# A change to a kernel

A Trainium2 kernel in raw Bass. Each change is traced through the code before it is run; then its result is given, and at the end why.

## The inputs

From the reference program:

~~~python
D_MODEL = 1024
BATCH = 1
SEQ = 256
DEPTH = 4
GRID_W = 64
CTX_LEN = 256
N_MIXERS = 3
EPS = 1e-6
NEG_INF = -1e30
ROPE_BASE = 10000.0
ADA_STD = 0.02
A_HEADS = 16
A_KV_HEADS = 4
A_HEAD_DIM = 64
A_WINDOW = 128
A_BLOCK = 128
A_WIDTH = A_HEADS * A_HEAD_DIM
A_KV_WIDTH = A_KV_HEADS * A_HEAD_DIM
A_IN = 2 * A_WIDTH + 2 * A_KV_WIDTH
B_HEADS = 8
B_NOPE = 128
B_ROPE = 64
B_VDIM = 128
B_Q_RANK = 256
B_KV_RANK = 128
B_BLOCK = 128
B_WIDTH = B_HEADS * B_VDIM
B_IN = B_Q_RANK + B_KV_RANK + B_ROPE + B_WIDTH
C_HEADS = 4
C_QK_DIM = 128
C_V_DIM = 256
C_QK_WIDTH = C_HEADS * C_QK_DIM
C_WIDTH = C_HEADS * C_V_DIM
C_CONV = 5
C_CHUNK = 128
C_IN = 2 * C_QK_WIDTH + 3 * C_WIDTH + 4 * C_HEADS
F_BIAS = 3.0
DEPTH_2 = 1
HEAD_DIM = 64
NSA_HEADS = 8
NSA_KV_GROUPS = 2
SWA_HEADS = 8
SWA_KV_GROUPS = 2
FOX_HEADS = 8
MIX_WIDTH = 8 * HEAD_DIM
N_BRANCH = 3
Q_BLOCK = 128
CMP_LEN = 32
CMP_STRIDE = 16
CMP_HIDDEN = 256
SLC_LEN = 64
SLC_TOPK = 8
NSA_WINDOW = 256
SWA_WINDOW = 128
def setup_inputs(seed=0):
    out = dict(first_inputs(seed))
    for name, value in second_inputs(seed + 1).items():
        if name != "x":
            out[name + "_2"] = value
    return out
def setup_inputs(seed=0):
    import zlib
    import numpy as np
    out = dict(_drawn_inputs(seed))
    spreads = {}
    factors = {'l0_sink': 8.0,
     'l1_g_qa': 3.462,
     'l3_sink': 8.0,
     'norm_mix_2': 3.319,
     'qk_gain_2': 5.247,
     'cmp_pos_2': 4.487,
     'sinks_2': 22.164,
     'conv_b_2': 6.197,
     'norm_ffn_2': 4.503}
    for name, (base, spread) in spreads.items():
        noise = np.random.default_rng([zlib.crc32(name.encode()), seed]).standard_normal(out[name].shape)
        drawn = base * np.exp(spread * noise) if base else spread * noise
        out[name] = jnp.asarray(drawn.astype(out[name].dtype))
    for name, factor in factors.items():
        out[name] = (out[name] * factor).astype(out[name].dtype)
    return out
~~~

## The kernel

This version passes the check below. Parts that the changes do not touch are left out, as marked.

~~~python
from contextlib import ExitStack
import numpy as np
import concourse.bass as bass
from concourse import mybir
F32 = mybir.dt.float32
ALU = mybir.AluOpType
ACT = mybir.ActivationFunctionType
AX_X = mybir.AxisListType.X
P = 128
D = 1024
DC = D // P
SEQ = 256
# ... lines 13 to 18 stand in the diff
ROWS = 3
SLOTS = 8
PADS = 7
HEAD_LAG = 9
TURN_LAG, OUT_LAG = 2, 3
# ... lines 24 to 32 left out
BUCKETS = 32
MERGED = 3
EARLY = 4
EPS = 1e-6
NEG = -1e30
# ... lines 38 to 47 stand in the diff
    blocks = []
    blocks += [(f"0 ada {i}", BLOCK) for i in range(EARLY)]
    for layer, kind in enumerate(KINDS):
        if kind == "window":
            late = ("ada 4", "ada 5") if layer == 0 else ()
            blocks += [(f"{layer} {n}", BLOCK) for n in late + ("q0", "q1", "kv", "z0")]
            blocks += [(f"{layer + (what == 'ada')} {what}{'' if what == 'z' else ' '}{i}", BLOCK) for what, i in BESIDE_BLOCKS[layer]]
# ... lines 55 to 58 left out
        else:
            blocks += [(f"{layer} gates", DC * 16)]
            blocks += [(f"{layer} {n}", BLOCK) for n in ("qk0", "qk1", "v0", "v1", "o0", "o1", "z0", "z1")]
        if kind != "window":
            blocks += [(f"{layer + 1} ada {i}", BLOCK) for i in range(EARLY)]
        blocks += [(f"{layer} out0", BLOCK), (f"{layer} out1", BLOCK)]
        if layer + 1 < len(KINDS):
            blocks += [(f"{layer + 1} ada {i}", BLOCK) for i in range(EARLY, 6)]
    blocks += [(f"s p{i}", BLOCK) for i in range(7)]
    blocks += [("s small", DC * 32), ("s cmp_k", BLOCK), ("s cmp_v", BLOCK), ("s m0", BLOCK), ("s cmp_w2", 4 * DIM2)]
# ... lines 69 to 80 left out
def group_stages():
    va = lambda n: ("va" * n)[:n]
    out = []
    for layer, kind in enumerate(KINDS):
        last = layer == len(KINDS) - 1
        q_tiles = LT if last else TILES
        if layer == 0:
            out += [("0 ada", "v" * 2 * EARLY)]
        out += [(f"{layer} hT", va(DC))]
        gate = (f"{layer} gate", ("a" if kind == "mlstm" else "v") * (2 if last else 4))
        if kind == "window":
            out += [("0 ada gate", "v" * 4)] if layer == 0 else []
            out += [(f"{layer} qkv", "".join("v" if what in ("q rope", "k rope") else "a" for what, _ in WINDOW_QKV)), gate]
            out += [(f"{layer} z0", "v")]
            for what, i, _ in BESIDE[layer]:
                out += [(f"{layer} z{i}", "v")] if what == "z" else [(f"{layer + 1} ada{2 * i}", "v"), (f"{layer + 1} ada{2 * i + 1}", "v")]
# ... lines 97 to 104 left out
        if kind != "window":
            out += [(f"{layer + 1} ada{i}", "v") for i in range(2 * EARLY)]
        out += [(f"{layer} oT", va(DC)), (f"{layer} y", "v" * 2 * q_tiles)]
        if not last:
            out += [(f"{layer + 1} ada gate", "v" * 4)]
# ... lines 110 to 121 left out
BESIDE_STAGES = [f"{_l + (_w == 'ada')} {_w}{_j}" for _l, _steps in BESIDE.items() for _w, _i, _ in _steps
                 for _j in ((_i,) if _w == "z" else (2 * _i, 2 * _i + 1))] + ["s m"]
BANK_OF, BEFORE, _holder = [], [], {}
for _stage, (_first, _n) in STAGES.items():
    for _g in range(_first, _first + _n):
        _last = BANK_OF[-1] if BANK_OF else -1
        BANK_OF.append((_last + 1) % (2 if _stage in BESIDE_STAGES else BANKS))
        BEFORE.append(_holder.get(BANK_OF[-1]))
        _holder[BANK_OF[-1]] = _g
# ... lines 131 to 149 left out
def build(nc, dram, out):
    with ExitStack() as ctx:
        def sbuf(name, shape):
            return ctx.enter_context(nc.sbuf_tensor(name, shape, F32))
        sems = {}
        def flag(name):
            if name not in sems:
                sems[name] = ctx.enter_context(nc.semaphore(name.replace(" ", "_")))
# ... lines 158 to 164 stand in the diff
        probs = sbuf("probs", [P, ROWS, HALF + 4])
# ... lines 166 to 172 stand in the diff
        power = sbuf("power", [P, 80])
        gates = sbuf("gates_sb", [P, TILES, 16])
        logf = sbuf("logf", [P, TILES, 8])
        gsum = sbuf("gsum", [P, TILES, 8])
        negf = sbuf("negf", [P, TILES, 8])
        table = sbuf("table_sb", [BUCKETS, 16])
        half_gain = sbuf("half_gain", [P, 16])
# ... lines 180 to 192 left out
        qk_tanh = probs[:, :, 0:HALF]
# ... lines 194 to 198 left out
        hT2 = HT[:, 0:2048].rearrange("p (c t) -> p c t", c=DC)
# ... lines 200 to 227 left out
        small = probs.rearrange("p b n -> p (b n)")
        cscore = small[:, 0:240].rearrange("p (t h n) -> p t h n", t=LT, h=HEADS2)
        cbias = small[:, 240:480].rearrange("p (t h n) -> p t h n", t=LT, h=HEADS2)
        cstat = small[:, 480:512].rearrange("p (t s h) -> p t s h", t=LT, s=2)
        gates2 = gates.rearrange("p t n -> p (t n)").rearrange("p (t n) -> p t n", t=LT)
        pcT = spare[0:N_CMP, 1024:2048].rearrange("p (h t) -> p h t", h=HEADS2)
        negc_rows = XN[0:8, 0:2048].rearrange("p (r t) -> p r t", r=8)
# ... lines 235 to 241 stand in the diff
        o_bank = [bank[2], bank[7]]
        ff_banks = [bank[3], bank[4], bank[5], bank[6]]
        scratch = nc.dram_tensor("rev_scratch", (16, 384), F32, kind="Internal").ap()
        made, saved_v, saved_a = flag("made"), flag("saved_by_vector"), flag("saved_by_scalar")
# ... lines 246 to 261 left out
        def rows(t):
            return slice(t * P, (t + 1) * P)
        attention = {}
        for layer in (0, 3):
            units = []
            for half, t in [(half, t) for half in range(2) for t in range(LT if layer == 3 else TILES)]:
                lat = t < LT
                keys = slice(0, 2 * SEQ) if lat else slice(SEQ, 2 * SEQ)
                for h in range(A_HEADS // 2 * half, A_HEADS // 2 * (half + 1)):
                    kv, c = h // 4, 4 * (h // 8) + h % 4
                    at = slice(64 * (kv % 2), 64 * (kv % 2) + 64)
                    cols = slice(A_DIM * h, A_DIM * (h + 1))
                    units.append(dict(
                        scores=[(qT[at, c, rows(t)], kT[at, kv // 2, keys])],
# ... lines 276 to 281 left out
        for t in range(TILES):
            lat = t < LT
            keys = slice(0, 2 * SEQ) if lat else slice(SEQ, 2 * SEQ)
            for h in range(B_HEADS):
                at, cols = slice(64 * (h % 2), 64 * (h % 2) + 64), slice(B_V * h, B_V * (h + 1))
                units.append(dict(
                    scores=[(qT[:, h, rows(t)], kT[:, h, keys]), (q_rope[at, h // 2, rows(t)], k_rope[at, keys])],
# ... lines 289 to 294 left out
        for t in range(LT):
            n = P * (t + 1)
            at_keys = lambda m: m[:, SEQ - n:SEQ]
            for kind in ("selected", "window", "sliding", "forget"):
                for h in range(HEADS2):
                    g = h // 4
                    if kind == "forget":
                        at, qc, kchunk, k0 = slice(64 * (h % 2), 64 * (h % 2) + 64), 8 + h // 2, 12 + h // 2, 512 + 64 * h
                    else:
                        at, qc = slice(64 * g, 64 * g + 64), h % 4 + (4 if kind == "sliding" else 0)
# ... lines 305 to 307 left out
                    scores = [(qkT[at, qc, rows(t)], qkT[at, kchunk, 0:n])]
                    if kind == "forget":
                        scores.append((ones[0:8, :], negc_rows[:, h, 0:n]))
# ... lines 311 to 339 left out
        for layer, kind in enumerate(KINDS):
# ... lines 341 to 350 left out
                    roots[f"{NEXT[layer]} pre {t - 1}"] = (t - 1, t, D)
        roots["s qk"], roots["s kc"] = (0, 76, DIM2), (76, 77, DIM2)
        for t in range(LT):
            roots[f"s ffn {t}"] = (t, t + 1, D)
# ... lines 355 to 361 stand in the diff
            if i >= 2 * EARLY:
                return STAGES[f"{layer} ada gate"][0] + i - 2 * EARLY
            return STAGES[f"{layer} ada{i}"][0] if layer else STAGES["0 ada"][0] + FIRST_ORDER.index(i)
        def z_group(layer, i):
            return STAGES[f"{layer} z{i}"][0] if KINDS[layer] == "window" else STAGES[f"{layer} z"][0] + i
        merge_beside, merge_saves, rest = {}, {}, DC * (12 - MERGED)
        for p in range(rest):
            step = (len(attention["2"]) - 2) * p // rest
            merge_beside.setdefault(step, []).append((MERGED + p // DC, p % DC))
            if p % DC == DC - 1:
                merge_saves[step + 1] = MERGED + p // DC
        def beside(layer):
            products, turns, tanhs, z_saves, ada_saves, step = {}, {}, {}, {}, {}, 0
            for what, i, per_step in BESIDE[layer]:
                for at in range(0, DC, per_step):
                    products[step] = (what, i, range(at, at + per_step))
                    step += 1
                if what == "z":
                    tanhs[step], z_saves[step + 1] = i, i
                else:
                    ada_saves[step], turns[step + 1], ada_saves[step + 2] = 2 * i, i, 2 * i + 1
                    step += 1
            return products, turns, tanhs, z_saves, ada_saves
        z_before, y_before, total = {}, {}, 0
        for layer in range(len(KINDS)):
            z_before[layer] = y_before[layer] = total
            total += 2 * (LT if layer == 3 else TILES)
        def rank_gain(i):
            return vcol("g_qa")[:, i:i + 1] if i < 2 else vcol("g_kva")
# ... lines 391 to 397 left out
        def turned_pair(gain):
            return lambda i, ps: [(hT2[:, 4 * (i % 2) + j, rows(i // 2)], ps[:, rows(j)],
# ... lines 400 to 408 left out
        def _(pe):
            mm = nc.tensor.matmul
            def begin(g):
                assert g == groups_begun[0], (g, groups_begun, [n for n, (b, k) in STAGES.items() if b <= g < b + k])
                groups_begun[0] += 1
                if BEFORE[g] is not None:
                    by_v, by_a = saved_counts(BEFORE[g] + 1)
                    if owner(BEFORE[g], "v"):
                        pe.wait_ge(saved_v, by_v)
                    else:
                        pe.wait_ge(saved_a, by_a)
                return bank[BANK_OF[g]]
# ... lines 421 to 424 left out
            def project(g, pairs, out=None, stop_inc=True):
                ps = begin(g)
                dst = ps[0:pairs[0][0].shape[1], 0:pairs[0][1].shape[1]]
                for k, (a, b) in enumerate(pairs):
                    last = mm(dst, a, b, start=(k == 0), stop=(k == len(pairs) - 1))
                return last.then_inc(made, 1)
            def weights_done():
                block_free_at.append(groups_begun[0])
            def turn_group(g, sources):
                ps = begin(g)
                at = 0
                for src in sources:
                    k, m = src.shape
                    last = nc.tensor.transpose(ps[0:m, at:at + k], src, ident[0:k, 0:k])
                    at += k
                last.then_inc(made, 1)
            def by_chunk(w, width, a, b):
                return lambda k: w[:, k * width + a:k * width + b]
            def token_major(groups, name, src, tiles, chunks=DC, width=HALF, a=0, b=HALF):
                w = by_chunk(weights(name), width, a, b)
                for g, t in zip(groups, tiles):
                    last = project(g, [(src[:, k, rows(t)], w(k)) for k in range(chunks)])
                return last
            def feature_major(groups, w, src, firsts, width=HALF, chunks=DC, n=2 * SEQ):
# ... lines 449 to 451 left out
            def modulation_products(layer, i, chunks):
                g = modulation_group(layer, 2 * i)
                if chunks[0] == 0:
                    begin(g)
                w = ring[:, 0, :] if (layer, i) == (0, 0) else weights(f"{layer} ada {i}")
# ... lines 457 to 471 stand in the diff
                    modulation_turn(layer + 1, turns[i])
                if i in products:
                    what, j, chunks = products[i]
                    if what == "z":
# ... lines 476 to 481 left out
            def z_products(layer, tiles, i, chunks):
                g = z_group(layer, i)
                if chunks[0] == 0:
                    begin(g)
                w = weights(f"{layer} z{i // tiles}")
                for k in chunks:
                    last = mm(bank[BANK_OF[g]][:, :], hT[:, k, rows(i % tiles)], w[:, k * HALF:(k + 1) * HALF],
                              start=(k == 0), stop=(k == DC - 1))
                if chunks[-1] == DC - 1:
                    last.then_inc(made, 1)
                    if i % tiles == tiles - 1:
                        weights_done()
            def merge_products(j, g, chunks):
                if chunks[0] == 0:
                    begin(g)
                w = weights(f"s m{j // 2}")
                for k in chunks:
                    last = mm(bank[BANK_OF[g]][:, :], hT2[:, k, rows(j % 2)], w[:, k * HALF:(k + 1) * HALF],
                              start=(k == 0), stop=(k == DC - 1))
                if chunks[-1] == DC - 1:
                    last.then_inc(made, 1)
                    if j % 2:
                        weights_done()
            def merge_group(j):
                merge_products(j, STAGES[f"s m{j}"][0], range(DC))
            def modulation_blocks(layer, which):
                for i in which:
                    modulation_products(layer, i, range(DC))
                    modulation_turn(layer, i)
            def gate_groups(layer):
                for i, g in enumerate(groups_of(f"{layer} gate")):
                    pe.wait_ge(flag("diagonals"), sum(2 if l == 3 else 4 for l in range(layer)) + i + 1)
                    project(g, [(ones, diag[:, i // 2, i % 2, :])])
            def turn_x(stage, value, tiles):
                pe.wait_ge(flag("normed"), value)
                for c, g in enumerate(groups_of(stage)):
                    turn_group(g, [xn[:, t, rows(c)] for t in range(tiles)])
                wait_saved(pe, stage)
            def turn_pair(stage, before):
                for i, g in enumerate(groups_of(stage)):
                    pe.wait_ge(flag("normed"), before + i // 2 + 1)
                    turn_group(g, [xn[:, i // 2, rows(4 * (i % 2) + j)] for j in range(4)])
                wait_saved(pe, stage)
            def rope_groups(stage, raw_stage, sources):
                wait_saved(pe, raw_stage)
                for g, src in zip(groups_of(stage), sources):
                    project(g, [(turn, src)])
            def attend(key):
                units, u0 = attention[key], first_unit[key]
                n, groups_before = len(units), groups_begun[0]
                def scores(i):
# ... lines 533 to 535 left out
                    for k, (a, b) in enumerate(q["scores"]):
                        last = mm(score_bank[u % 2][:, 0:q["n"]], a, b, start=(k == 0), stop=(k == len(q["scores"]) - 1))
                    last.then_inc(scores_made, 1)
                def turn_rows(i):
# ... lines 540 to 543 left out
                    for s in range(q["n"] // P):
                        last = nc.tensor.transpose(turned_bank[u % 2][:, rows(s)], probs[:, u % ROWS, rows(s)], ident)
                    last.then_inc(turned_made, 1)
                def outputs(i):
# ... lines 548 to 552 left out
                    for s, val in enumerate(q["values"]):
                        last = mm(o_bank[u % 2][:, 0:w], probs_t[:, u % 2, rows(s)], val,
# ... lines 555 to 574 left out
            def mlstm():
                n, groups_before = len(decay), groups_begun[0]
                def scores(i):
                    q, pair = decay[i], i // 2
                    if pair >= 2:
                        pe.wait_ge(d_prod, 2 * pair - 2)
                    first = q["first"]
                    mm(score_bank[pair % 2][:, 0:2 * SEQ - first], qT[:, q["h"], rows(q["t"])],
                       qT[:, 4 + q["h"], first:2 * SEQ], start=True, stop=True).then_inc(d_scores, 1)
                def turn_rows(i):
# ... lines 585 to 588 left out
                    for j, s in enumerate(q["seen"]):
                        at = P * s - q["a"]
                        last = nc.tensor.transpose(turned_bank[i % 2][:, rows(j)], probs[:, i % ROWS, at:at + P], ident)
                    last.then_inc(d_turned, 1)
                def outputs(i):
# ... lines 594 to 597 left out
                    for j, s in enumerate(q["seen"]):
                        last = mm(o_bank[i % 2][:, 0:C_V], probs_t[:, i % 2, rows(j)], v[:, s, C_V * q["h"]:C_V * (q["h"] + 1)],
# ... lines 600 to 612 left out
            def output_projection(layer, tiles):
                for c, g in enumerate(groups_of(f"{layer} oT")):
                    if KINDS[layer] == "mlstm":
                        pe.wait_ge(flag("heads_normed"), C_HEADS * (TILES - 1) + c * P // C_V + 1)
                    turn_group(g, [o[:, t, rows(c)] for t in range(tiles)])
# ... lines 618 to 627 left out
            pe.wait_ge(flag("cond_ready"), 1)
# ... lines 629 to 635 left out
            for layer, kind in enumerate(KINDS):
# ... lines 637 to 686 left out
                else:
# ... lines 688 to 712 left out
                    last.then_inc(made, 1)
# ... lines 714 to 733 left out
            project(g, [(w[:, 32 * k:32 * k + 32], hT2[:, k, :]) for k in range(DC)])
            weights_done()
            pe.wait_ge(saved_v, V_UPTO[g + 1])
            turn_group(g + 1, [small_logits[:, rows(t)] for t in range(LT)])
            for i, g in enumerate(groups_of("s zT")):
                c0 = 1024 if i == 0 else 384
                turn_group(g, [vv[:, t, c0:c0 + P] for t in range(LT)])
            pe.wait_ge(flag("hot_in"), 16)
            for t, g in enumerate(groups_of("s biasc")):
                ps = begin(g)
                for j in range(N_CMP):
                    last = mm(ps[:, 8 * j:8 * j + 8], cmp_hot[:, j, rows(t)], table[:, 0:8], start=True, stop=True)
                last.then_inc(made, 1)
# ... lines 747 to 754 left out
            for i, g in enumerate(groups_of("s hidT")):
                turn_group(g, [hid[:, i, rows(k)] for k in range(2)])
            merge_group(1)
            wait_saved(pe, "s hidT")
            ps = begin(STAGES["s cmp"][0])
            w = weights("s cmp_w2")[:, 0:4 * DIM2].rearrange("p (w k d) -> p w k d", w=2, k=2)
            for k in range(2):
                mm(ps[0:30, 0:DIM2], hidT[:, 0, k, :], w[:, 0, k, :], start=(k == 0), stop=(k == 1))
            for g in range(2):
                for k in range(2):
                    last = mm(ps[0:N_CMP, DIM2 * (g + 1):DIM2 * (g + 2)], hidT[:, 1, k, N_CMP * g:N_CMP * (g + 1)],
                              w[:, 1, k, :], start=(k == 0), stop=(k == 1))
            last.then_inc(made, 1)
            weights_done()
            ps = begin(STAGES["s cum"][0])
            pe.wait_ge(flag("logf_ready"), 2)
            mm(ps[:, 0:8], upto, logf[:, 0, :], start=True, stop=True)
            mm(ps[:, 8:16], ones, logf[:, 0, :], start=True, stop=False)
            mm(ps[:, 8:16], upto, logf[:, 1, :], start=False, stop=True).then_inc(made, 1)
            pe.wait_ge(flag("mirror_in"), 16)
            for i, g in enumerate(groups_of("s bias")):
                project(g, [(mirror, bias_mirror[:, 2 * i:2 * i + 2, :].rearrange("p h j -> p (h j)"))])
            pe.wait_ge(flag("kc_ready"), 1)
            turn_group(STAGES["s cmpT"][0], [kc])
            wait_saved(pe, "s cum")
            turn_group(STAGES["s cumT"][0], [gsum[:, t, :] for t in range(LT)])
            pe.wait_ge(flag("qk_normed"), LT)
            for i, g in enumerate(groups_of("s qkT")):
                turn_group(g, [qk[:, t, rows(c)] for c in range(2 * i, min(2 * i + 2, 19)) for t in range(LT)])
            wait_saved(pe, "s qkT")
            for i, g in enumerate(groups_of("s sc")):
                ps = begin(g)
                at = slice(64 * (i % 2), 64 * (i % 2) + 64)
                for h in range(4):
                    last = mm(ps[:, N_CMP * h:N_CMP * (h + 1)], qkT[at, h, rows(i // 2)], kcT[at, :], start=True, stop=True)
                last.then_inc(made, 1)
            merge_group(2)
            pe.wait_ge(flag("g_rows_ready"), 2)
            for i, g in enumerate(groups_of("s pT")):
                t = i // 2
                pe.wait_ge(flag("cprobs_ready"), t + 1)
                turn_group(g, [cscore[:, t, 4 * (i % 2) + j, :] for j in range(4)])
                if i % 2:
                    wait_saved(pe, "s pT", i + 1)
                    ps = bank[7]
                    if t:
                        pe.wait_ge(flag("oc_saved"), t)
                    for h in range(HEADS2):
                        last = mm(ps[:, DIM2 * h:DIM2 * (h + 1)], pcT[:, h, :], vc[:, h // 4, :], start=True, stop=True)
# ... lines 804 to 807 left out
            for i, g in enumerate(groups_of("s oT")):
                turn_group(g, [o2[:, i // 2, t, P * (2 * (i % 2) + j):P * (2 * (i % 2) + j + 1)] for j in range(2) for t in range(LT)])
            wait_saved(pe, "s oT")
            groups = list(groups_of("s branch"))
            for m in range(3):
                w = weights(f"s branch{m}")
                for half in range(2):
                    for t in range(LT):
                        last = project(groups[4 * m + 2 * half + t],
                                       [(o2T[:, 4 * m + k, rows(t)], w[:, D * k + HALF * half:D * k + HALF * (half + 1)])
# ... lines 818 to 821 left out
            for i, g in enumerate(groups_of("s yT")):
                turn_group(g, [merged[:, t, rows(c)] for c in (2 * i, 2 * i + 1) for t in range(LT)])
# ... lines 824 to 829 left out
            for f, g in enumerate(groups_of("s ff")):
                w = weights(f"s ff{f // 2}")
                ps = begin(g)
                for part in range(2):
                    for k in range(DC):
                        a = k * HALF + SEQ * part + P * (f % 2)
                        last = mm(ps[:, SEQ * part:SEQ * (part + 1)], w[:, a:a + P], hT2[:, k, :],
                                  start=(k == 0), stop=(k == DC - 1))
                last.then_inc(made, 1)
# ... lines 839 to 841 left out
            for f in range(FFC):
                w = weights(f"s down{f // 4}")
                for t in range(LT):
                    for half in range(2):
                        a = D * (f % 4) + HALF * half
                        last = mm(ff_banks[2 * t + half][:, :], act[:, f, rows(t)], w[:, a:a + HALF],
# ... lines 848 to 851 left out
        def _(dve):
# ... lines 853 to 855 left out
            def step(ins):
# ... lines 857 to 860 left out
            def wait_made(g):
                dve.wait_ge(made, g + 1)
                return bank[BANK_OF[g]]
# ... lines 864 to 872 left out
                            last = vec_op.tensor_scalar(dst, src, by, None, ALU.mult)
                        else:
                            last = vec_op.tensor_scalar(dst, src, by, plus, ALU.mult, ALU.add)
                    last.then_inc(saved_v, 1)
# ... lines 877 to 883 stand in the diff
                                         vcol(f"{layer} b_ada")[:, at].unsqueeze(2).broadcast_to([P, 4, 2]), ALU.add)\
                        .then_inc(saved_v, 1)
            def beside_step(layer, i):
                z_saves, ada_saves = beside(layer)[3:5]
# ... lines 888 to 898 left out
            def gate_diagonals(layer):
                dve.wait_ge(saved_v, V_UPTO[STAGES[f"{layer} ada gate"][0] + 4])
                dve.wait_ge(made, STAGES[f"{layer} hT"][0] + DC)
                step(vec_op.tensor_tensor(mod[:, 16:24, :], mod[:, 16:24, :],
                                          vcol(f"{layer} g_post").unsqueeze(2).broadcast_to([P, 8, 2]), ALU.mult))
                settle()
                for i, g in enumerate(groups_of(f"{layer} gate")):
                    for j in range(4):
                        c = 16 + 4 * (i % 2) + j
                        last = vec_op.tensor_scalar(diag[:, i // 2, i % 2, rows(j)], ident, mod[:, c, i // 2:i // 2 + 1],
# ... lines 909 to 922 left out
            def rope(groups, targets):
                for i, (g, dst) in enumerate(zip(groups, targets)):
                    ps = wait_made(g)
                    tmp = probs[:, i % 2, 0:SEQ]
                    vec_op.tensor_tensor(tmp, ps[:, 0:SEQ], sin, ALU.mult)
                    step(vec_op.tensor_tensor(dst, dst, cos, ALU.mult))
# ... lines 929 to 936 left out
            def attend(key):
                units, u0 = attention[key], first_unit[key]
                n = len(units)
                def row_maximum(i):
# ... lines 941 to 944 left out
                    if q["sink"] is not None:
                        vec_op.tensor_copy(probs[:, u % ROWS, q["n"]:q["n"] + 1], q["sink"])
                    step(vec_op.tensor_tensor_reduce(
                        probs[:, u % ROWS, 0:q["n"]], score_bank[u % 2][:, 0:q["n"]], q["mask"], 1.0,
# ... lines 949 to 952 left out
                def save_output(i):
                    u, q, s = u0 + i, units[i], (u0 + i) % SLOTS
                    dve.wait_ge(probs_made, u + 1)
                    step(vec_op.reciprocal(stat[:, 3, s:s + 1], stat[:, 2, s:s + 1]))
                    if q["factor"] is not None:
                        settle()
                        step(vec_op.tensor_tensor(stat[:, 3, s:s + 1], stat[:, 3, s:s + 1], q["factor"], ALU.mult))
# ... lines 960 to 983 left out
            def mlstm(layer):
# ... lines 985 to 992 left out
                step(last)
# ... lines 994 to 998 left out
                for c in range(8):
# ... lines 1000 to 1002 left out
                    step(vec_op.tensor_scalar(dst, pad[:, :, 0:SEQ], w(0), None, ALU.mult))
                    for j in range(1, C_TAPS):
                        settle()
                        last = vec_op.scalar_tensor_tensor(dst, pad[:, :, j:j + SEQ], w(j), dst, ALU.mult, ALU.add)
                        if j < C_TAPS - 1:
                            step(last)
# ... lines 1009 to 1015 left out
                step(vec_op.tensor_scalar(negf[:, :, :], cum, -1.0, None, ALU.mult))
# ... lines 1017 to 1032 left out
                def row_maximum(i):
# ... lines 1034 to 1039 left out
                    step(vec_op.tensor_tensor_reduce(
                        probs[:, i % ROWS, 0:width], grow[:, 4 * q["d"] + q["h"], q["a"]:q["b"]], q["mask"], 1.0, LOWEST,
# ... lines 1042 to 1044 left out
                def product(i):
# ... lines 1046 to 1049 left out
                    vec_op.tensor_tensor_reduce(
                        probs[:, i % ROWS, 0:width], score_bank[i // 2 % 2][:, q["a"] - q["first"]:q["b"] - q["first"]], probs[:, i % ROWS, 0:width],
                        0.25 * float(C_QK) ** -0.5, 0.0, ALU.mult, ALU.add, stat[:, 2, s:s + 1]).then_inc(d_prod, 1)
                def save_output(i):
                    q, s = decay[i], i % SLOTS
                    dve.wait_ge(d_prod, i + 1)
                    step(vec_op.scalar_tensor_tensor(stat[:, 3, s:s + 1], stat[:, 2, s:s + 1], -1.0, stat[:, 4, s:s + 1],
                                                     ALU.mult, ALU.max))
                    settle()
                    step(vec_op.tensor_tensor(stat[:, 3, s:s + 1], stat[:, 3, s:s + 1], stat[:, 2, s:s + 1], ALU.max))
                    settle()
                    step(vec_op.reciprocal(stat[:, 3, s:s + 1], stat[:, 3, s:s + 1]))
# ... lines 1062 to 1073 left out
                def normalise_head(j):
                    t, h = j // C_HEADS, j % C_HEADS
                    dve.wait_ge(flag("roots_done"), root_at[f"{layer} head {j}"])
                    cols = slice(C_V * h, C_V * (h + 1))
# ... lines 1078 to 1097 left out
            def residual(layer, tiles):
# ... lines 1099 to 1104 left out
                for i in range(n):
# ... lines 1106 to 1108 left out
                    cols = slice(HALF * half, HALF * (half + 1))
# ... lines 1110 to 1118 left out
                    save_modulation(layer + 1, 2 * EARLY + 1)
                normalise(f"{NEXT[layer]} pre", tiles - 1)
                if layer < 3:
                    save_modulation(layer + 1, 2 * EARLY + 2)
                    save_modulation(layer + 1, 2 * EARLY + 3)
# ... lines 1124 to 1130 stand in the diff
                    for i in FIRST_ORDER[:-3]:
                        save_modulation(0, i)
                    dve.wait_ge(flag("x_in"), 32)
                    for t in range(TILES):
# ... lines 1135 to 1203 left out
            step(vec_op.tensor_tensor(gsum[:, 0:LT, :], gates2[:, :, 24:32],
# ... lines 1205 to 1231 left out
            step(vec_op.tensor_scalar(gates2[:, :, 0:24], gates2[:, :, 0:24], 0.5, 0.5, ALU.mult, ALU.add))
# ... lines 1233 to 1260 left out
            for t in range(LT):
# ... lines 1262 to 1268 left out
                step(vec_op.tensor_tensor(cscore[:, t], cscore[:, t], seen, ALU.add))
                settle()
                step(vec_op.tensor_reduce(cstat[:, t, 0, :], cscore[:, t], AX_X, ALU.max))
# ... lines 1272 to 1284 left out
            for t in range(LT):
# ... lines 1286 to 1294 left out
                vec_op.tensor_tensor(o2[:, 0, t, :].rearrange("p (h d) -> p h d", d=DIM2),
                                     bank[7][:, :].rearrange("p (h d) -> p h d", d=DIM2), g0, ALU.mult).then_inc(flag("oc_saved"), 1)
# ... lines 1297 to 1342 left out
        def _(sc):
            act_op = nc.scalar.activation
            def wait_made(g):
                sc.wait_ge(made, g + 1)
# ... lines 1347 to 1412 left out
            def mlstm(layer):
# ... lines 1414 to 1442 left out
                def exponentials(i):
# ... lines 1444 to 1446 left out
                    act_op(probs[:, i % ROWS, 0:width], probs[:, i % ROWS, 0:width], ACT.Exp, bias=stat[:, 1, s:s + 1])
# ... lines 1448 to 1486 left out
            act_op(mod[:, 0:8, :], cond[:, :, :], ACT.Tanh, scale=0.5).then_inc(flag("cond_tanh"), 1)
# ... lines 1488 to 1565 left out
        def _(pool):
            steps = flag("gpsimd_step")
            taken = [0]
            def step(ins):
                taken[0] += 1
                ins.then_inc(steps, 1)
                pool.wait_ge(steps, taken[0])
            def root(name):
                a, b, features = roots[name]
                step(nc.gpsimd.tensor_scalar(rstd[:, a:b], sq[:, a:b], 1.0 / features, EPS, ALU.mult, ALU.add))
# ... lines 1576 to 1581 stand in the diff
            def root_of_x(name):
                squares[0] += 1
                pool.wait_ge(flag("squares_made"), squares[0])
                root(name)
            for t in range(TILES):
                root_of_x(f"0 pre {t}")
            for layer, kind in enumerate(KINDS):
                if layer == 3:
                    pool.wait_ge(made, STAGES["3 hT"][0] + DC)
# ... lines 1591 to 1605 left out
                for t in range(tiles + 1):
                    if t < tiles:
                        pool.wait_ge(flag("y_squared"), y_before[layer] + tiles + t + 1)
                        step(nc.gpsimd.tensor_tensor(sq[:, 4 + 2 * t:5 + 2 * t], sq[:, 4 + 2 * t:5 + 2 * t],
# ... lines 1610 to 1626 left out
        def _(sp):
            sp.dma_start(cond[:, :, :], dram["cond"]).then_inc(flag("cond_in"), 16)
            for i, (_, used) in enumerate(BLOCKS):
                if i >= RING:
                    if i - RING < len(block_free_at):
                        sp.wait_ge(made, block_free_at[i - RING])
# ... lines 1633 to 1639 left out
                if i == 0:
                    sp.dma_start(consts[:, :], dram["consts"]).then_inc(flag("constants_in"), 16)
# ... lines 1642 to 1648 left out
            for t in range(LT):
                sp.wait_ge(flag("out_ready"), t + 1)
                sp.dma_start(out[0, rows(t), :], x[:, t, :]).then_inc(flag("out_written"), 16)
            sp.wait_ge(flag("out_written"), 16 * LT)
def columns_of(v):
    return np.asarray(v).reshape(-1, P).T
# ... lines 1655 to 1659 left out
def lay_out_weights(w):
    out = {}
    for layer, kind in enumerate(KINDS):
        g = lambda n: np.asarray(w[f"l{layer}_{n}"])
        for i in range(6):
            out[f"{layer} ada {i}"] = block_of(g("w_ada")[:, i * HALF:(i + 1) * HALF])
# ... lines 1666 to 1673 left out
        elif kind == "latent":
            kpe = w_in[:, 384:448]
            out[f"{layer} down"] = block_of(np.concatenate([w_in[:, :384], kpe, kpe], axis=1))
            out[f"{layer} z0"], out[f"{layer} z1"] = block_of(w_in[:, 448:960]), block_of(w_in[:, 960:])
            uq = g("w_uq").reshape(B_QR, B_HEADS, B_NOPE + B_ROPE)
            uq = np.concatenate([uq[:, :, :B_NOPE].reshape(B_QR, -1), uq[:, :, B_NOPE:].reshape(B_QR, -1)], axis=1)
            out[f"{layer} uq"] = block_of(uq)
            ukv = g("w_ukv").reshape(B_KVR, B_HEADS, B_NOPE + B_V)
            out[f"{layer} ukv"] = np.concatenate(
                [ukv[:, :, :B_NOPE].reshape(B_KVR, -1), ukv[:, :, B_NOPE:].reshape(B_KVR, -1)], axis=1)
# ... lines 1684 to 1695 left out
    join = lambda *n: np.concatenate([cols[x] for x in n], axis=1)
# ... lines 1697 to 1703 left out
    out["s cmp_w2"] = np.concatenate([block_of(np.asarray(w["cmp_w2_2"])[0, i]) for i in range(2)], axis=1)
# ... lines 1705 to 1709 left out
    for i in range(FFC // 2):
        at = slice(2 * P * i, 2 * P * (i + 1))
        out[f"s ff{i}"] = block_of(np.concatenate([gate[:, at], up[:, at]], axis=1))
    for i in range((FFC + 3) // 4):
        out[f"s down{i}"] = block_of(down[HALF * i:HALF * (i + 1)])
    stream = np.zeros((len(BLOCKS), P, BLOCK), np.float32)
# ... lines 1716 to 1719 left out
def lay_out_vectors(w):
    out = {}
    for layer in range(len(KINDS)):
# ... lines 1723 to 1731 left out
    out["gain"] = np.concatenate([gain, gain], axis=1).T
# ... lines 1733 to 1737 left out
    token = np.arange(SEQ)
    ends = np.arange(N_CMP) * CMP_STRIDE + CMP_LEN - 1
    mask = np.where(token[:, None] >= ends[None], 0.0, NEG).astype(np.float32)
    out["cmp_mask"] = mask.reshape(LT, P, N_CMP).transpose(1, 0, 2).reshape(P, -1)
    out["cmp_any"] = (token >= ends[0]).astype(np.float32).reshape(LT, P).T
    return np.ascontiguousarray(np.concatenate([out[n] for n in VECTORS], axis=1), dtype=np.float32)
def shape_constants():
    eye = np.eye(P, dtype=np.float32)
    turn = np.zeros((P, P), np.float32)
    for m in range(P):
        turn[m ^ 1, m] = -1.0 if m % 2 == 0 else 1.0
    ones = np.ones((P, P), np.float32)
    upto, since = np.triu(ones), np.tril(ones)
    mirror = np.ascontiguousarray(eye[::-1])
    token = np.arange(SEQ)
    n_freq = A_DIM // 4
    inv = (np.float32(10000.0) ** (-np.arange(n_freq, dtype=np.float32) / n_freq)).astype(np.float32)
# ... lines 1755 to 1761 stand in the diff
        masks[0, :, t, :SEQ] = np.where(np.abs(t * P + q - k) <= 128, 0.0, NEG)
    masks[0, :, 3, :SEQ] = np.where(P + q >= k, 0.0, NEG)
    for t in range(LT):
        masks[1, :, t, :SEQ] = np.where(k <= t * P + q, 0.0, NEG)
        masks[1, :, 2 + t, :SEQ] = np.where(k >= t * P + q, 0.0, NEG)
    d = np.arange(SEQ)
    ratio = (np.log(np.maximum(d, 1).astype(np.float32) / np.float32(16)) / np.float32(np.log(128 / 16))).astype(np.float32)
    bucket = np.where(d < 16, d, np.minimum(16 + (ratio * 16).astype(np.int32), BUCKETS - 1))
    reach = SEQ - 1 - np.arange(384)
    rev = ((bucket[np.maximum(reach, 0)][None] == np.arange(BUCKETS)[:, None]) & (reach >= 0)[None]).astype(np.float32)
    rev_mask = np.zeros((2 * HEADS2, 384), np.float32)
    rev_mask[:, reach < 0] = NEG
    rev_mask[HEADS2:, reach >= 128] = NEG
    ends = np.arange(N_CMP) * CMP_STRIDE + CMP_LEN - 1
    dist = token[None, :] - ends[:, None]
    cmp_hot = ((bucket[np.maximum(dist, 0)][None] == np.arange(BUCKETS)[:, None, None]) & (dist >= 0)[None])
    cmp_hot = cmp_hot.astype(np.float32).reshape(BUCKETS, N_CMP * SEQ)
    return {"consts": consts.astype(np.float32), "masks": masks.reshape(2, P, 4 * HALF), "rev_hot": rev,
            "rev_mask": rev_mask, "cmp_hot": cmp_hot}
def kernel(**inputs):
# ... lines 1782 to 1788 left out
    pair = np.stack([np.asarray(inputs["c"])[0], np.asarray(inputs["c_ctx"])])
    arrays["cond"] = pair.reshape(2, DC, P).transpose(2, 1, 0)
# ... lines 1791 to 1798 left out
~~~

## The check

Each version is built for the chip and then run in the instruction-level simulator with its race detector on. The run must end, and the outputs must be finite and agree with the reference within bounds. A version can fail by a data race, a semaphore race, a deadlock, NaN or inf, wrong values, a read of memory that it has not written, or a refusal by the build. The simulator fills memory that was never written with NaN and refuses most reads of bytes that still belong to an earlier tile. The race detector takes semaphore waits and drains, with what follows from them, as order. Queue order serves between TensorE's matmuls and transposes, except in the row-tile case below; on another engine it does not order a compute instruction's write after an earlier compute instruction's read, whatever the distance. It also counts as data races, when nothing orders them, two engines on one PSUM bank and 32-partition quadrant, reads included; two matmuls from different row tiles of one tiling mode into one bank and quadrant; and two Pool instructions in which different Q7 cores both read or both write the same 16 partitions, the cores being counted from each operand's start partition. A wait on an engine's compute instruction covers its earlier compute instructions. Most reads of SBUF or PSUM bytes last written under another tensor's name are refused, padding included.

## Change 1, to the kernel above

~~~diff
--- before.py
+++ after.py
@@ -13,6 +13,7 @@
 LT = SEQ // P
 TILES = 2 * LT
 HALF = 512
+STRIP = 32
 BLOCK = DC * HALF
 RING = 3
 BANKS = 4
@@ -38,10 +39,10 @@
 LOWEST = -3.0e38
 KINDS = ("window", "latent", "mlstm", "window")
 NEXT = (1, 2, 3, "s")
-BESIDE = {0: [("z", 1, 2), ("z", 2, 2), ("z", 3, 2), ("ada", 0, 2), ("ada", 1, 2), ("z", 4, 2), ("z", 5, 2),
-              ("z", 6, 2), ("z", 7, 2), ("ada", 2, 1), ("ada", 3, 1)],
-          1: [("ada", 0, 1), ("ada", 1, 1), ("ada", 2, 2), ("ada", 3, 2)],
-          2: [("ada", 0, 1), ("ada", 1, 1), ("ada", 2, 2), ("ada", 3, 2)],
+BESIDE = {0: [("z", 1, 2), ("z", 2, 2), ("z", 3, 2), ("ada", 0, 8), ("ada", 1, 8), ("z", 4, 2), ("z", 5, 2),
+              ("z", 6, 2), ("z", 7, 2), ("ada", 2, 8), ("ada", 3, 8)],
+          1: [("ada", 0, 8), ("ada", 1, 8), ("ada", 2, 8), ("ada", 3, 8)],
+          2: [("ada", 0, 8), ("ada", 1, 8), ("ada", 2, 8), ("ada", 3, 8)],
           3: [("z", 1, 1), ("z", 2, 1), ("z", 3, 1)]}
 BESIDE_BLOCKS = {0: [("ada", 0), ("ada", 1), ("z", 1), ("ada", 2), ("ada", 3)], 3: [("z", 1)]}
 def weight_blocks():
@@ -158,7 +159,7 @@
             return sems[name]
         ring = sbuf("ring", [P, RING, BLOCK])
         arena = sbuf("arena", [P, 8 * 4096])
-        consts = sbuf("consts_sb", [P, 6 * P + 2 * SEQ])
+        consts = sbuf("consts_sb", [P, 6 * P + 2 * SEQ + 2])
         masks = sbuf("masks_sb", [P, 4, HALF])
         vec = sbuf("vec", [P, N_VECTORS])
         gate_rows = sbuf("gate_rows", [P, 2, D])
@@ -166,7 +167,8 @@
         probs_t = sbuf("probs_t", [P, 2, HALF])
         cond = sbuf("cond_sb", [P, DC, 2])
         mod = sbuf("mod", [P, 24, 2])
-        mod_row = sbuf("mod_row", [2, HALF])
+        mod_row = sbuf("mod_row", [P, HALF])
+        cond_strip = sbuf("cond_strip", [P, DC, STRIP])
         stat = sbuf("stat", [P, 5, SLOTS])
         sq = sbuf("sq", [P, 80])
         rstd = sbuf("rstd", [P, 80])
@@ -235,7 +237,8 @@
         negcT = probs_t[0:8, 0, 0:SEQ]
         cst = lambda i: consts[:, P * i:P * (i + 1)]
         ident, turn, ones, upto, since, mirror = (cst(i) for i in range(6))
-        cos, sin = consts[:, 6 * P:6 * P + SEQ], consts[:, 6 * P + SEQ:]
+        cos, sin = consts[:, 6 * P:6 * P + SEQ], consts[:, 6 * P + SEQ:6 * P + 2 * SEQ]
+        row_sums = consts[:, 6 * P + 2 * SEQ:]
         vcol = lambda name: vec[:, VECTORS[name][0]:VECTORS[name][0] + VECTORS[name][1]]
         bank = [ctx.enter_context(nc.psum_tensor(f"bank{i}", [P, HALF], F32)) for i in range(8)]
         score_bank, turned_bank = [bank[4], bank[5]], [bank[3], bank[6]]
@@ -355,7 +358,7 @@
         root_at = {name: i + 1 for i, name in enumerate(roots)}
         x_before = [0, 4, 8, 12]
         def row_buffer(layer, i):
-            return probs[0:2, 0, 0:HALF] if layer == 0 and i % 2 else mod_row
+            return probs[:, 0, 0:HALF] if layer == 0 and i % 2 else mod_row
         def group_of_qkv(layer, what, c):
             return STAGES[f"{layer} qkv"][0] + WINDOW_QKV.index((what, c))
         def modulation_group(layer, i):
@@ -457,15 +460,19 @@
                 for k in chunks:
                     if (layer, i) == (0, 0) and k % (DC // 2) == 0:
                         pe.wait_ge(flag("first_half_in") if k == 0 else weights_in[0], 16)
-                    last = mm(bank[BANK_OF[g]][0:2, :], cond[:, k, :], w[:, k * HALF:(k + 1) * HALF],
-                              start=(k == 0), stop=(k == DC - 1))
+                    strip = slice(STRIP * (k % 4), STRIP * (k % 4 + 1))
+                    last = mm(bank[BANK_OF[g]][strip, :], cond_strip[:, k, :], w[:, k * HALF:(k + 1) * HALF],
+                              start=(k < 4), stop=(k >= 4), tile_position=(0, strip.start))
                 if chunks[-1] == DC - 1:
                     last.then_inc(made, 1)
                     weights_done()
             def modulation_turn(layer, i):
                 g = modulation_group(layer, 2 * i + 1)
                 pe.wait_ge(saved_v, V_UPTO[modulation_group(layer, 2 * i) + 1])
-                turn_group(g, [row_buffer(layer, i)[:, rows(j)] for j in range(4)])
+                ps = begin(g)
+                for j in range(4):
+                    last = mm(ps[:, 2 * j:2 * j + 2], row_buffer(layer, i)[:, rows(j)], row_sums, start=True, stop=True)
+                last.then_inc(made, 1)
             def beside_step(layer, i):
                 products, turns = beside(layer)[0:2]
                 if i in turns:
@@ -877,7 +884,7 @@
             def save_modulation(layer, i):
                 ps = wait_made(modulation_group(layer, i))
                 if i % 2 == 0:
-                    vec_op.tensor_copy(row_buffer(layer, i // 2)[:, :], ps[0:2, :]).then_inc(saved_v, 1)
+                    vec_op.tensor_copy(row_buffer(layer, i // 2)[:, :], ps[:, :]).then_inc(saved_v, 1)
                 else:
                     at = slice(4 * (i // 2), 4 * (i // 2) + 4)
                     vec_op.tensor_tensor(mod[:, at, :], ps[:, 0:8].rearrange("p (j r) -> p j r", r=2),
@@ -1124,7 +1131,8 @@
             dve.wait_ge(flag("cond_tanh"), 1)
             step(vec_op.scalar_tensor_tensor(cond[:, :, :], mod[:, 0:8, :], 1.0, cond[:, :, :], ALU.add, ALU.mult))
             settle()
-            vec_op.tensor_scalar(cond[:, :, :], cond[:, :, :], 0.5, None, ALU.mult).then_inc(flag("cond_ready"), 1)
+            dve.wait_ge(flag("strip_cleared"), 1)
+            vec_op.tensor_scalar(cond_strip[:, :, 0:2], cond[:, :, :], 0.5, None, ALU.mult).then_inc(flag("cond_ready"), 1)
             for layer, kind in enumerate(KINDS):
                 tiles = LT if layer == 3 else TILES
                 if layer == 0:
@@ -1576,6 +1584,7 @@
                 nc.gpsimd.tensor_tensor(rstd[:, a:b], rstd[:, a:b], power[:, a:b], ALU.pow).then_inc(flag("roots_done"), 1)
             def load_masks(which):
                 pool.dma_start(masks[:, :, :].rearrange("p s k -> p (s k)"), dram["masks"][which]).then_inc(flag("masks_in"), 16)
+            nc.gpsimd.memset(cond_strip[:, :, :], 0.0).then_inc(flag("strip_cleared"), 1)
             step(nc.gpsimd.memset(power[:, :], -0.5))
             step(nc.gpsimd.memset(sq[:, 76:80], 0.0))
             squares = [0]
@@ -1755,7 +1764,9 @@
     ang = np.concatenate([(token // 64).astype(np.float32)[:, None] * inv,
                           (token % 64).astype(np.float32)[:, None] * inv], axis=1)
     pair = (np.arange(P) % A_DIM) // 2
-    consts = np.concatenate([eye, turn, ones, upto, since, mirror, np.cos(ang).T[pair], np.sin(ang).T[pair]], axis=1)
+    row_sums = (np.arange(P)[:, None] % STRIP == np.arange(2)[None]).astype(np.float32)
+    consts = np.concatenate([eye, turn, ones, upto, since, mirror, np.cos(ang).T[pair], np.sin(ang).T[pair], row_sums],
+                            axis=1)
     q, k = np.arange(P)[:, None], token[None, :]
     masks = np.zeros((2, P, 4, HALF), np.float32)
     for t in range(LT):
~~~

### Trace

1. The hunks in order.
 - `STRIP = 32` is added.
 - `BESIDE`: every `("ada", i, 1)` or `("ada", i, 2)` entry of layers 0, 1 and 2 becomes `("ada", i, 8)`. The z entries stay.
 - `consts` grows by 2 columns.
 - `mod_row` goes from [2, 512] to [P, 512]. `cond_strip` [P, 8, 32] is new.
 - `sin` gets an explicit end. `row_sums` names the last two columns of `consts`.
 - `row_buffer` returns 128 partitions of `probs[:, 0, 0:HALF]` or `mod_row`.
 - `modulation_products` writes four column strips of one bank. `modulation_turn` uses four matmuls against `row_sums`, not transposes.
 - `save_modulation` copies 128 partitions.
 - The DVE writes `cond_strip[:, :, 0:2]` after `strip_cleared`. Pool clears the strip. The host adds the `row_sums` columns.

2. Strip matmuls. For k = 0..7, `strip` is 0:32, 32:64, 64:96, 96:128, then the same again. `start=(k < 4)` opens each strip once, and `stop=(k >= 4)` closes each once. The suspicion: does a second `start` in the same bank clear the bits of another strip? The Trainium skill's PSUM page says a zero region is the bank times the quadrants written, so the start at 32:64 leaves 0:32 alone. Each strip then holds chunks k and k+4. The lhsT is [128, 32] and the output 32 partitions, with column tile 0/32/64/96 equal to the start partition and K = 128 in row tile 0. All four are column tiles of one row position, so no cross-row-tile clash arises. The increment sits on k = 7, the last issued, and matmuls complete in order. The strips are sound.

3. Values of the turn. `row_sums[p, r]` is 1 where p % 32 == r, r in {0, 1}. lhsT = `row_buffer[:, rows(j)]` is [128, 128], rhs is [128, 2], out is `ps[:, 2j:2j+2]`: feature m gets the sum over the four strips of row r. That is the sum of all eight chunks, in the layout `"p (j r) -> p j r"` reads. Partitions 2..31 of each strip come from zero columns of `cond_strip`, so they hold 0, and 0 times 0 adds nothing. Each j has `start=True` in a bank where earlier columns are already finished; only bits are cleared, so their data stays. Fine.

4. Who writes `cond_strip` before PE reads it? Pool's memset fills all of it and increments `strip_cleared` to 1; the DVE runs `dve.wait_ge(flag("strip_cleared"), 1)` and then writes columns 0:2 with `cond_ready`; PE has `pe.wait_ge(flag("cond_ready"), 1)`. The chain orders memset, write and read. `cond` is read after `settle()`. This closes on those waits.

5. `row_sums` lies in `consts`, filled by one DMA, which increments `constants_in`. The PE wait for it is in a line left out, though `ident` of the same tensor served the old turn at the same place. The host array is 768 + 512 + 2 = 1282 columns, equal to the tile's.

6. Space grows by 1024 + 8 bytes per partition; `mod_row` already took its bytes on all partitions. The full total cannot be formed, since `N_VECTORS`, the width of `vec`, is set in left-out lines.

7. Now the schedule. The suspicion: does `beside` still work when an ada product takes one step? Its lines:
 `products[step] = (what, i, range(at, at + per_step))`, `step += 1`, and for ada `ada_saves[step], turns[step + 1], ada_saves[step + 2] = 2 * i, i, 2 * i + 1`, `step += 1`.
 Layer 0 by hand. z1 takes steps 0..3, z2 4..7, z3 8..11, with `tanhs[12] = 3`, `z_saves[13] = 3`.
 - ada 0: `products[12]`, step 13, `ada_saves[13] = 0`, `turns[14] = 0`, `ada_saves[15] = 1`, step 14.
 - ada 1: `products[14]`, step 15, `ada_saves[15] = 2`, `turns[16] = 1`, `ada_saves[17] = 3`, step 16.
 Key 15 is written twice; the value 1 is lost. In the old schedule with 2 per step, ada 0 took 12..15, with saves at 16 and 18, and ada 1 took 17..20 with its save at 21. No key met another.

8. Middle and last trips. z4 to z7 take 16..31. ada 2: product 32, saves at 33 (value 4) and 35 (value 5), next step 34. ada 3: product 34, save at 35 with value 6. So 5 is lost as well; 7 stays at 37. In layers 1 and 2, from step 0: key 3 is 1 then 2, key 5 is 3 then 4, key 7 is 5 then 6; three saves vanish in each.

9. What does a lost save do? The DVE's `beside_step` takes `z_saves, ada_saves = beside(layer)[3:5]`; its remaining lines are left out, but the lost value is in neither dict. `save_modulation(1, 1)` therefore has no entry left in the schedule. It would have written `mod[:, 0:4, :]` and carried `.then_inc(saved_v, 1)`. The stage table still lists `("1 ada1", "v")`, so the expected counts include it.

10. Follow the semaphore. Let N be `saved_v` once `1 ada0` is saved. PE at step 14: `modulation_turn(1, 0)` waits for `V_UPTO` through `1 ada0`, which is N, and passes. It makes `1 ada1`, then the product begins `1 ada2`; the two-bank alternation makes its predecessor in that bank `1 ada0`, again N. The DVE at step 15 saves `1 ada2`: `saved_v` = N + 1.
 PE at step 16: `modulation_turn(1, 1)` runs `pe.wait_ge(saved_v, V_UPTO[modulation_group(layer, 2 * i) + 1])`, counting `1 ada1` and `1 ada2`: N + 2. The next DVE save is `1 ada3` at step 17, which waits `made` for the very turn PE holds back. The z3 save was already step 13 and z4 has not begun. PE waits for N + 2 with N + 1 there, so no further group is made.

11. Could something fail before that? The initial layer 0 adas use `FIRST_ORDER`, not `beside`, so the shortage starts only in layer 0's attention. PE's group order in `begin` still holds: turn before product at one step gives ada0, ada1, ada2, ada3. The assert there does not fire. The wider `probs` row buffer is written and read behind the same `saved_v` and `made` waits as partitions 0:2 were.

12. Weighing. The strip arithmetic and clearing close. The key collision in `ada_saves` is certain on every schedule: a missing increment that PE waits for, while the DVE waits for PE. A check in an unseen line or a space refusal is a lesser possibility. The forecast is a hang in layer 0's attention at beside step 16.

Verdict before the run: it deadlocks (chance of passing: 3 in 100).

### Result

The version deadlocked.

~~~text
DeadlockException: Deadlock detected!
simulate(): machine quiescent with 19 timeline(s) still parked — deadlock:
  core 0 I-10073: parked on SemWait { wait: SyncWait { sync_type: semaphore, id: 110, ant_name: Some("turned_made"), wait_mode: sem_ge_imm, wait_value: Some(15), wait_reg: None }, receive_overhead_ns: 4 }
  core 0 I-11780: parked on SemWait { wait: SyncWait { sync_type: semaphore, id: 152, ant_name: Some("y_squared"), wait_mode: sem_ge_imm, wait_value: Some(5), wait_reg: None }, receive_overhead_ns: 35 }
  core 0 I-12057: parked on SemWait { wait: SyncWait { sync_type: semaphore, id: 100, ant_name: Some("made"), wait_mode: sem_ge_imm, wait_value: Some(60), wait_reg: None }, receive_overhead_ns: 0 }
[cut]
~~~

## Trying a fix

Steps 7 to 10 found it. `turned_made` 15 shows attention stopped midway; `y_squared` 5 is Pool waiting on layer 0's residual, a follow-on. The owner of `made` 60 is not shown. Saves fall at s+1 and s+3, so the next product must start at s+3.

~~~diff
--- before.py
+++ after.py
@@ -384,5 +384,5 @@
                 else:
                     ada_saves[step], turns[step + 1], ada_saves[step + 2] = 2 * i, i, 2 * i + 1
-                    step += 1
+                    step += 2
             return products, turns, tanhs, z_saves, ada_saves
         z_before, y_before, total = {}, {}, 0
~~~

Layer 0 now saves at 13, 15, 16, 18 and 35, 37, 38, 40; layers 1 and 2 at 1, 3, 4, 6, 7, 9, 10, 12. No key repeats, and all lie within layer 0's 64 and layer 1's 32 units. At 13 and 35 a z save shares its step with an ada save; their order stands in left-out lines, but the next turn waits for both. The strip code, still unrun in attention, is the remaining risk. Chance of passing: 82 in 100.

The patched version passed the check.

The run confirms that the patch cures the fault, with the strips kept; it was not run on a chip. It gives up the step that a turn shared with the next product. Other places would also keep the keys apart, such as 4 chunks per step in `BESIDE`; that was not run. "must start at s+3" is too strong: s+3 is the earliest start, and s+4 also keeps the keys apart. "still unrun in attention" is false: the products at steps 12 and 14 precede the stall. The z save order rested on left-out lines.

## Why change 1 failed

Each key of `ada_saves` holds one save, so no two entries may name the same key; the rule comes from the code of `beside`. Before the change every ada product took at least four steps, which kept the keys apart. A chip would hang too: the Trainium skill's page on debugging hangs lists unsatisfiable semaphore waits as a cause.

The trace in hindsight. The forecast was right. Steps 7 and 10 decided it, and both hold. Step 9 rested on left-out lines of the Vector `beside_step`, step 10 on the unprinted definition of `V_UPTO`, and step 5 on an unseen wait for `constants_in`. The failing run shows that the build accepts the kernel and its space. The patched version keeps the strips, `row_sums` and the clearing of `cond_strip`, so the simulator accepts those; their behaviour on a chip is not run.

To carry over. When a change shortens an entry in a table of steps that also schedules later events at fixed offsets, list the dictionary keys of all the entries and check that none is overwritten, since a lost save is also a lost semaphore increment.
